# A change to a kernel

A Trainium2 kernel in Tile. Each change is traced through the code before it is run; then its result is given, and at the end why.

## The inputs

From the reference program:

~~~python
D_MODEL = 1024
BATCH = 1
SEQ = 1024
DEPTH = 1
GRID_W = 64
CTX_LEN = 256
S5_WIDTH = D_MODEL // 2
S5_GROUP = 16
S5_GROUPS = S5_WIDTH // S5_GROUP
S5_STATE = 64
CONV_WIDTH = D_MODEL - S5_WIDTH
CONV_K = 31
MIX_WIDTH = S5_WIDTH + CONV_WIDTH
IN_COLS = S5_WIDTH + 2 * CONV_WIDTH
D_FF = 4 * D_MODEL
EPS_RMS = 1e-6
EPS_LN = 1e-5
DT_MIN = 1e-3
DT_MAX = 1e-1
kernel_name = "hybrid_s5_conformer_prefix_dit_block"
_drawn_inputs = setup_inputs
def setup_inputs(seed: int = 0) -> dict:
    key = jax.random.key(seed)
    ks = jax.random.split(key, 26)
    f32 = jnp.float32
    G, P, H = S5_GROUPS, S5_STATE, S5_GROUP
    def nrm(k, shape, scale):
        return jax.random.normal(k, shape, f32) * scale
    return {
        'x': nrm(ks[0], (BATCH, SEQ, D_MODEL), 1.0),
        'c': nrm(ks[1], (BATCH, D_MODEL), 1.0),
        'ctx': nrm(ks[2], (BATCH, CTX_LEN, D_MODEL), 1.0),
        'c_ctx': nrm(ks[3], (D_MODEL,), 1.0),
        'ada_w': nrm(ks[4], (DEPTH, D_MODEL, 6 * D_MODEL), 0.5 * D_MODEL ** -0.5),
        'ada_b': nrm(ks[5], (DEPTH, 6 * D_MODEL), 0.01),
        'norm1_g': 1.0 + nrm(ks[6], (DEPTH, D_MODEL), 0.02),
        'w_in': nrm(ks[7], (DEPTH, D_MODEL, IN_COLS), D_MODEL ** -0.5),
        's5_lam_re': -0.5 + nrm(ks[8], (DEPTH, 2, G, P), 0.01),
        's5_lam_im': jnp.pi * jnp.arange(P, dtype=f32) + nrm(ks[9], (DEPTH, 2, G, P), 0.01),
        's5_log_dt': jax.random.uniform(ks[10], (DEPTH, 2, G), f32, math.log(DT_MIN), math.log(DT_MAX)),
        's5_b_re': nrm(ks[11], (DEPTH, 2, G, P, H), (2 * H) ** -0.5),
        's5_b_im': nrm(ks[12], (DEPTH, 2, G, P, H), (2 * H) ** -0.5),
        's5_c_re': nrm(ks[13], (DEPTH, 2, G, H, P), P ** -0.5),
        's5_c_im': nrm(ks[14], (DEPTH, 2, G, H, P), P ** -0.5),
        's5_d': nrm(ks[15], (DEPTH, G, H), 1.0),
        's5_w_glu': nrm(ks[16], (DEPTH, S5_WIDTH, S5_WIDTH), S5_WIDTH ** -0.5),
        'conv_w': nrm(ks[17], (DEPTH, CONV_K, CONV_WIDTH), CONV_K ** -0.5),
        'conv_b': nrm(ks[18], (DEPTH, CONV_WIDTH), 0.01),
        'conv_ln_g': 1.0 + nrm(ks[19], (DEPTH, CONV_WIDTH), 0.02),
        'conv_ln_b': nrm(ks[20], (DEPTH, CONV_WIDTH), 0.01),
        'w_out': nrm(ks[21], (DEPTH, MIX_WIDTH, D_MODEL), MIX_WIDTH ** -0.5),
        'norm2_g': 1.0 + nrm(ks[22], (DEPTH, D_MODEL), 0.02),
        'mlp_w1': nrm(ks[23], (DEPTH, D_MODEL, D_FF), D_MODEL ** -0.5),
        'mlp_w2': nrm(ks[24], (DEPTH, D_FF, D_MODEL), D_FF ** -0.5),
        'final_g': 1.0 + nrm(ks[25], (D_MODEL,), 0.02),
    }
def setup_inputs(seed=0):
    import zlib
    import numpy as np
    out = dict(_drawn_inputs(seed))
    spreads = {}
    factors = {'ctx': 64.0,
     'c_ctx': 64.0,
     'ada_b': 3.626,
     'norm1_g': 8.0,
     's5_lam_re': 64.0,
     's5_lam_im': 34.824,
     's5_log_dt': 41.904,
     's5_b_re': 48.48,
     's5_b_im': 49.656,
     's5_c_re': 49.048,
     's5_c_im': 49.4,
     'conv_b': 30.375,
     'conv_ln_g': 30.072,
     'conv_ln_b': 58.818,
     'norm2_g': 5.96,
     'final_g': 7.992}
    for name, (base, spread) in spreads.items():
        noise = np.random.default_rng([zlib.crc32(name.encode()), seed]).standard_normal(out[name].shape)
        drawn = base * np.exp(spread * noise) if base else spread * noise
        out[name] = __import__('jax').numpy.asarray(drawn.astype(out[name].dtype))
    for name, factor in factors.items():
        out[name] = (out[name] * factor).astype(out[name].dtype)
    return out
~~~

## The kernel

This version passes the check below. Parts that the changes do not touch are left out, as marked.

~~~python
from contextlib import ExitStack
import concourse.bass as bass
import concourse.tile as tile
from concourse import mybir
from concourse._compat import with_exitstack
F32 = mybir.dt.float32
F32R = mybir.dt.float32r
I32 = mybir.dt.int32
ENG = mybir.EngineType
AF = mybir.ActivationFunctionType
ALU = mybir.AluOpType
P = 128
PSUM = bass.MemoryType.PSUM
DRAM = bass.MemoryType.DRAM
MUL, ADD, SUB = ALU.mult, ALU.add, ALU.subtract
TWO_PI = 6.283185307179586
C1 = 6.28125
C2 = 4058.0 / 2097152.0
C3 = TWO_PI - C1 - C2
MAGIC = 12582912.0
SM_CV, SM_AB1, SM_AB2, SM_N1, SM_N2, SM_NF, SM_CB, SM_LG, SM_LB = 0, 16, 32, 64, 72, 80, 88, 92, 96
SM_LR, SM_LI, SM_LD, SM_J = 100, 132, 164, 196
NSM = 222
NCC, NV, NX, NH, NG, NP_, NWP, NSL, NTP, NGT, NU, NSQ, T_AHEAD, DS = 4, 12, 10, 21, 12, 6, 12, 34, 3, 3, 3, 6, 2, 2048
NBC, NSI = 2, 2
L_S5, L_SP, L_CV, L_AD, L_OS, L_N1 = 20000, 20000, 20000, 20000, 50000, 50000
N1_ORD = "S0 S1 U0 S2 U1 L0 S3 U2 L1 A0 U3 L2 A1 L3 A2 B0 A3 B1 C0 D0 C1 D1 B2 C2 D2 B3 C3 D3 E0 F0 G0 H0 E1 F1 G1 H1 E2 F2 G2 H2 E3 F3 G3 H3"
ZO = "z2 c3 g0 v0 g1 v1 t0 l3 g2 v2 t1 g3 v3 t2 t3"
S_ORD, S_ORD2 = "0x1w2w3yc", "x0wABw1CD2EF3GHyzabcdefghijklmnop"
EAs = "SSVSSSVSSVSVSVSV"
ECs = "SVSVSVSV"
W_KINDS = ("w", "gate", "w", "tp", "w", "w", "cb", "w", "gate", "w", "w", "tp", "w", "gate", "w", "w", "cb", "w", "tp", "w")
R_KINDS = "sshshshs"
T_KINDS = "hhhc"
@with_exitstack
def hybrid_block_kernel(
    ctx: ExitStack,
    tc: tile.TileContext,
    xP, ctxP, xN, sm, cbc, ident, ada1, ada2, w_in, bc, dsk, w_glu, toep, w_out, w1, w2, out,
):
    nc = tc.nc
    V, S, G, T = nc.vector, nc.scalar, nc.gpsimd, nc.tensor
    def pool(name, bufs=1, space=None):
        kw = {} if space is None else {"space": space}
        return tc.tile_pool(name=name, bufs=bufs, **kw)
    def lane(offset):
        def deco(fn):
            def run(*a, **k):
                with tc.high_priority(offset):
                    return fn(*a, **k)
            return run
        return deco
    cst = ctx.enter_context(pool("cst"))
    wp = ctx.enter_context(pool("wp"))
    big = ctx.enter_context(pool("big"))
# ... lines 56 to 58 left out
    def mm_bank(shape=(P, 512), name="mm"):
        return psA.tile(list(shape), F32, tag="mm", bufs=4, name=name)
    def sp_bank(shape=(P, 512), name="sp"):
        return psB.tile(list(shape), F32, tag="sp", bufs=4, name=name)
    def slot(name, dt=F32):
        return big.tile([P, 512], dt, tag="s", bufs=NSL, name=name)
    def wtile(name, dt=F32):
        return wp.tile([P, 4, P], dt, tag="w", bufs=NWP, name=name)
    def wh(name, dt=F32):
        return hslot(name, dt).rearrange("p (k n) -> p k n", k=4)
    def wslot(name, dt=F32):
        return slot(name, dt).rearrange("p (k n) -> p k n", k=4)
    def low(t, h, l):
        S.activation(h, t, AF.Copy)
        V.tensor_tensor(l, t, h.bitcast(F32), op=SUB)
        return l
    class Weights:
        def __init__(self):
            self.src, self.raw, self.parts = [], {}, {}
            self.loaded = self.split = 0
# ... lines 79 to 81 left out
        def load(self, n, eng=G):
            while self.loaded < min(n, len(self.src)):
# ... lines 84 to 86 left out
                for k0 in range(0, k, 4):
                    t = wtile(f"wr{i}_{k0}")
# ... lines 89 to 91 left out
        def split_to(self, n):
            while self.split < min(n, self.loaded):
                i = self.split
                self.parts[i] = []
                for q, raw in enumerate(self.raw.pop(i)):
                    hi, lo = ((mk or wtile)(f"w{n}{i}_{q}", F32R) for n, mk in zip("hl", self.src[i][2:]))
# ... lines 98 to 108 left out
    def mm3(ps, w, xs):
        n = len(xs)
        for i, ((a, b), (xh, xl)) in enumerate(zip(w, xs)):
            T.matmul(ps, a, xh, start=i == 0, stop=False)
            T.matmul(ps, a, xl, start=False, stop=False)
            T.matmul(ps, b, xh, start=False, stop=i == n - 1)
    smt = cst.tile([P, NSM], F32)
    nc.sync.dma_start(out=smt, in_=sm)
    idt = cst.tile([P, P], F32)
    nc.sync.dma_start(out=idt, in_=ident)
    ones = cst.tile([P, P], F32)
    V.memset(ones, 1.0)
    nhalf = cst.tile([P, 1], F32)
    V.memset(nhalf, -0.5)
    pin = cst.tile([P, 1], F32)
    S.activation(pin, nhalf, AF.Silu)
    zl = cst.tile([1, P], mybir.dt.bfloat16)
    V.memset(zl, 0.0)
    zr = cst.tile([1, 512], mybir.dt.bfloat16)
    V.memset(zr, 0.0)
    nquart = cst.tile([P, 1], F32)
    V.memset(nquart, -0.25)
    eps_r = cst.tile([P, 1], F32)
    V.memset(eps_r, 1e-6)
    nhpi = cst.tile([P, 1], F32)
    V.memset(nhpi, -1.5707963)
    hpi = cst.tile([P, 1], F32)
    V.memset(hpi, 1.5707963)
    mod1 = cst.tile([P, 16, 2], F32)
    g1c = cst.tile([P, 2, 8], F32)
    m2c = cst.tile([P, 32], F32)
    g2c = cst.tile([P, 8], F32)
    class Sums:
        def __init__(self, atmp, tmp, n, name):
            self.atmp, self.tmp, self.n, self.name, self.acc = atmp, tmp, n, name, None
        def add(self, t):
            q = (self.tmp if self.acc is not None else self.atmp)(f"sq{self.name}")[:, :self.n]
            S.activation(q, t, AF.Square)
            if self.acc is None:
                self.acc = q
            else:
                V.tensor_tensor(self.acc, self.acc, q, op=ADD)
    def rsqrt_steps(v, y, t, E):
        E.tensor_scalar(y.bitcast(I32), v.bitcast(I32), -0.5, 1597463007.0, op0=MUL, op1=ADD)
        for _ in range(3 if E is V else 0):
            E.tensor_tensor(t, v, y, op=MUL)
            E.scalar_tensor_tensor(t, t, -0.5, y, op0=MUL, op1=MUL)
            E.scalar_tensor_tensor(y, t, 1.5, y, op0=ADD, op1=MUL)
        if E is V:
            return
        E.tensor_scalar(v, v, -0.5, None, op0=MUL)
        for _ in range(3):
            E.tensor_tensor(t, y, y, op=MUL)
            E.tensor_tensor(t, t, v, op=MUL)
            E.tensor_scalar(t, t, 1.5, None, op0=ADD)
            E.tensor_tensor(y, y, t, op=MUL)
    def inv_rms(accs, scale, eps, name, bank=sp_bank, E=G):
        rt = cst.tile([P, 3, 12], F32, tag="rt", bufs=3, name="rt" + name)
        b, ns = 0, []
        for j, a in enumerate(accs):
# ... lines 169 to 178 left out
        for j, n in enumerate(ns):
            rp = bank(name=f"rp{name}{j}")
# ... lines 181 to 186 left out
    def c4(name, dt=F32):
        return cc_p.tile([P, 1024], dt, tag="q", bufs=NCC, name=name)
    def gt_(name):
        return cc_p.tile([P, 512], F32, tag="gate", bufs=NGT, name=name)
# ... lines 191 to 193 left out
    def x2(name, dt=F32):
# ... lines 195 to 218 left out
    def split(t, name, mk, scale=1.0):
        h, l = mk(name + "h", F32R), mk(name + "l", F32R)
        S.activation(h, t, AF.Copy, scale=scale)
# ... lines 222 to 226 left out
    class Rows:
        def __init__(self, name, nb, E):
            self.name, self.nb, self.E, self.t = name, nb, E, []
            self.ss = cst.tile([P, 4, nb], F32, name=f"ss{name}")
# ... lines 231 to 292 left out
    LD = smt[:, SM_LD:SM_LD + NP]
# ... lines 294 to 297 left out
    def exp_parts(x):
        xc, kf, r, acc = reg(), reg(), reg(), reg()
        V.tensor_scalar(xc, x, 88.7, -104.0, op0=ALU.min, op1=ALU.max)
        V.tensor_scalar(kf, xc, 1.4426950408889634, MAGIC, op0=MUL, op1=ADD)
        V.tensor_scalar(kf, kf, MAGIC, None, op0=SUB)
# ... lines 303 to 309 left out
        V.tensor_scalar(k1, ki, 1, None, op0=ALU.arith_shift_right)
        V.tensor_tensor(k2, ki, k1, op=SUB)
# ... lines 312 to 316 left out
    p_, s1, s2 = exp_parts(LD)
    V.scalar_tensor_tensor(dt, p_, 1.0, s1, op0=ADD, op1=MUL)
    V.tensor_tensor(dt, dt, s2, op=MUL)
    ex = reg()
    V.tensor_tensor(ex, LR, dt, op=MUL)
    p_, s1, s2 = exp_parts(ex)
    mag, em1 = reg(), reg()
    V.tensor_tensor(s1, s1, s2, op=MUL)
    V.scalar_tensor_tensor(mag, p_, 1.0, s1, op0=ADD, op1=MUL)
    V.tensor_tensor(em1, p_, s1, op=MUL)
    V.scalar_tensor_tensor(em1, s1, -1.0, em1, op0=ADD, op1=ADD)
    th, nn, r2, rr = reg(), reg(), reg(), reg()
    V.tensor_tensor(th, LI, dt, op=MUL)
    V.tensor_scalar(nn, th, 1.0 / TWO_PI, MAGIC, op0=MUL, op1=ADD)
    V.tensor_scalar(nn, nn, MAGIC, None, op0=SUB)
# ... lines 332 to 335 left out
    sn, sh, cm1, are, aim = reg(), reg(), reg(), reg(), reg()
    S.activation(sn, rr, AF.Sin)
    S.activation(sh, rr, AF.Sin, scale=0.5)
    V.scalar_tensor_tensor(cm1, sh, -2.0, sh, op0=MUL, op1=MUL)
    V.scalar_tensor_tensor(are, cm1, 1.0, mag, op0=ADD, op1=MUL)
    V.tensor_tensor(aim, mag, sn, op=MUL)
    nre, den, t1, t2, fre, fim = reg(), reg(), reg(), reg(), reg(), reg()
    V.tensor_tensor(nre, mag, cm1, op=MUL)
    V.tensor_tensor(nre, nre, em1, op=ADD)
    V.tensor_tensor(den, LR, LR, op=MUL)
    V.tensor_tensor(t1, LI, LI, op=MUL)
    V.tensor_tensor(den, den, t1, op=ADD)
    V.reciprocal(den, den)
    V.tensor_tensor(t1, nre, LR, op=MUL)
    V.tensor_tensor(t2, aim, LI, op=MUL)
    V.tensor_tensor(t1, t1, t2, op=ADD)
    V.tensor_tensor(fre, t1, den, op=MUL)
    V.tensor_tensor(t1, aim, LR, op=MUL)
    V.tensor_tensor(t2, nre, LI, op=MUL)
    V.tensor_tensor(t1, t1, t2, op=SUB)
    V.tensor_tensor(fim, t1, den, op=MUL)
    r8 = tb_p.tile([P, NP], F32)
    V.tensor_tensor(r8, mag, mag, op=MUL)
    V.tensor_tensor(r8, r8, r8, op=MUL)
    V.tensor_tensor(r8, r8, r8, op=MUL)
    tu, t3, t4 = reg(), reg(), reg()
    K1 = 2608.0 / 2048.0
    K = 8.0 / TWO_PI
    V.tensor_scalar(t1, r2, 12288.0, 12288.0, op0=ADD, op1=SUB)
    V.tensor_tensor(t2, r2, t1, op=SUB)
    V.tensor_scalar(t3, t1, K1, None, op0=MUL)
    V.tensor_scalar(t4, t3, MAGIC, MAGIC, op0=ADD, op1=SUB)
    V.tensor_tensor(t3, t3, t4, op=SUB)
    V.tensor_scalar(t1, t1, K - K1, None, op0=MUL)
    V.scalar_tensor_tensor(t1, t2, K, t1, op0=MUL, op1=ADD)
    V.scalar_tensor_tensor(t1, nn, -C3 * K, t1, op0=MUL, op1=ADD)
    V.tensor_tensor(tu, t3, t1, op=ADD)
# ... lines 373 to 401 left out
        V.tensor_tensor(br, ar, ar, op=MUL)
        V.scalar_tensor_tensor(bi, ai, 2.0, ar.unsqueeze(1).to_broadcast([P, 2, NP]), op0=MUL, op1=MUL)
        V.tensor_tensor(br, br, t5, op=SUB)
# ... lines 405 to 410 left out
    def spread(src, n, d_rev, signs, nm):
        dst = tb_p.tile([P, 16, 2, 2, n], F32, name=nm)
        for d in range(2):
            h = slice(d * 64, d * 64 + 64)
            i = src[h, ::-1] if d == d_rev else src[h]
            S.activation(dst[h, :, 0], i.rearrange("p j (v g) -> p v g j", g=2), AF.Copy, scale=signs[0])
        S.activation(dst[:, :, 1], dst[:, :, 0], AF.Copy, scale=signs[0] * signs[1])
        return dst.rearrange("p v r g n -> p v (r g) n")
# ... lines 419 to 430 left out
    V.tensor_scalar(th_, tu, 3072.0, 3072.0, op0=ADD, op1=SUB)
    V.tensor_tensor(tl_, tu, th_, op=SUB)
# ... lines 433 to 439 left out
        V.tensor_tensor(pa, jb, th_.unsqueeze(1).to_broadcast(sh3), op=MUL)
        V.tensor_scalar(pb, pa, MAGIC, MAGIC, op0=ADD, op1=SUB)
        V.tensor_tensor(o, jb, tl_.unsqueeze(1).to_broadcast(sh3), op=MUL)
        V.tensor_tensor(pa, pa, pb, op=SUB)
        V.tensor_tensor(o, o, pa, op=ADD)
        V.tensor_scalar(pb, o, MAGIC, MAGIC, op0=ADD, op1=SUB)
        V.tensor_tensor(o, o, pb, op=SUB)
# ... lines 447 to 485 left out
    with tc.manual_schedule(engines={ENG.SP}), tc.high_priority():
# ... lines 487 to 504 left out
    def z_ctx(m):
# ... lines 506 to 511 left out
        z3 = zc[:, :256].rearrange("p (s c) -> p s c", c=32)
# ... lines 513 to 516 left out
        ps = mm_bank(name=f"z{m}_{hf}")
# ... lines 518 to 551 left out
        S.activation(q, q, AF.Abs, bias=nhalf)
        co = v25(f"co{u}")
        si = un.tile([P, 2, 640], F32, tag="si", bufs=NSI, name=f"si{u}")
        S.activation(co, q, AF.Sin, scale=6.283185, bias=nhpi)
        S.activation(f, f, AF.Abs, bias=nquart)
        S.activation(f, f, AF.Abs, bias=nhalf)
# ... lines 558 to 568 left out
        V.tensor_tensor(t, t, w, op=ADD)
# ... lines 570 to 576 left out
        ps = sp_bank((P, 4, P), f"tt{s}")
# ... lines 578 to 627 left out
    def s5_scan(s):
        u, e = divmod(s, 2)
        c0 = 2 * s
# ... lines 631 to 633 left out
        g2, w2 = gt.rearrange("p (r g) k -> p r (g k)", r=2), gw.rearrange("p (r k) -> p r k", r=2)
        V.tensor_tensor(w2, g2[:, ::-1], sin, op=MUL)
        V.tensor_tensor(g2, g2, cos, op=MUL)
        V.tensor_tensor(g2, g2, w2, op=ADD)
        for c in range(4):
            q = c0 + c % 2
            V.tensor_tensor_scan(
                gt[:, c], r8[:, q:q + 1].to_broadcast([P, 160]), gt[:, c], 0.0, op0=MUL, op1=ADD
            )
        gg[s] = gt, gw
    @lane(L_S5)
    def s5_x(s):
        cos, sin = (t.rearrange("p r (g k) -> p r g k", g=2)[:, :, :, 31:159] for t in ph.pop(s))
# ... lines 647 to 650 left out
        V.tensor_tensor(gt, gt, cos, op=MUL)
        x = x2(f"x{s}").rearrange("p (c k) -> p c k", k=P)
# ... lines 653 to 657 left out
    @lane(L_SP)
    def s5_yd(s):
        u, e = divmod(s, 2)
        if e == 0:
            yps[u] = sp_bank((P, 4, P), f"yp{u}")
            T.matmul(yps[u].rearrange("p g c -> p (g c)"), zl, zr, start=True, stop=False)
        yp, x, w = yps[u], gg.pop(s), wl.pop(s)
        for g in range(2):
            for r in range(2):
                c = 2 * r + g
                T.matmul(yp[:, 2 * e + g], w[:, c, 1:9].rearrange("p j h -> p (j h)"), x[:, c], start=False, stop=False)
        if e == 1:
            for g in range(4):
                T.matmul(yp[:, g], t1t[u][:, g], ut[u][:, g, 32:160], start=False, stop=g == 3)
    @lane(L_SP)
    def s5_y(u):
        m, half = divmod(u, 2)
        yp = yps.pop(u)
        ya = x2(f"ya{u}").rearrange("p (g c) -> p g c", c=P)
        ys = x2(f"ys{u}").rearrange("p (g c) -> p g c", c=P)
        S.activation(ys, yp, AF.Copy)
        S.activation(ya, yp, AF.Square, scale=0.044715 ** 0.5)
        V.scalar_tensor_tensor(ya, ya, 1.0, ys, op0=ADD, op1=MUL)
        S.activation(ya, ya, AF.Tanh, scale=0.7978845608028654)
        V.scalar_tensor_tensor(ys, ya, 1.0, ys, op0=ADD, op1=MUL)
# ... lines 683 to 685 left out
    gate, hct, hst = {}, {}, {}
    def cv_gate(m, hf):
# ... lines 688 to 691 left out
        pg = mm_bank(name=f"pg{m}_{hf}")
        mm3(pg, w, an[hf])
        gate[hf] = gt_(f"gate{m}_{hf}")
        with tc.high_priority(L_CV):
            S.activation(gate[hf], pg, AF.Tanh, scale=0.5)
    def cv_val(m, hf):
        i = wi[f"v{m}"]
        w = W.get(i)
        if hf == 0:
            W.ahead(i)
            hct[m] = c4(f"hc{m}")
        pv = mm_bank(name=f"pv{m}_{hf}")
        mm3(pv, w, an[hf])
        with tc.high_priority(L_CV):
            V.scalar_tensor_tensor(
                hct[m].rearrange("p (c s) -> p s c", s=8)[:, ::-1][:, hf * 4:hf * 4 + 4],
                gate[hf].rearrange("p (s c) -> p s c", c=P), 1.0, pv.rearrange("p (s c) -> p s c", c=P),
                op0=ADD, op1=MUL)
            if hf == 1:
                nc.sync.dma_start(out=Hd[m], in_=hct[m])
                hst[m] = c4(f"hs{m}").rearrange("p (b w) -> p b w", w=64)
                nc.sync.dma_start(out=hst[m], in_=Hd[m].rearrange("(b e) (r w) -> (e r) b w", e=8, w=64))
    @lane(L_CV)
    def cv_toep(m, hf):
        cp = mm_bank((P, 8, 64), f"cp{m}_{hf}")
        for q in range(2):
            tt = cc_p.tile([P, 4, P], F32, tag="tp", bufs=NTP, name=f"tp{m}_{hf}{q}")
            b0 = hf * 8 + q * 4
            G.dma_start(out=tt, in_=toep[:, m * 16 + b0:m * 16 + b0 + 4])
            for i in range(4):
                T.matmul(cp[:, q * 4 + i], tt[:, i], hst[m][:, b0 + i], start=True, stop=True)
        yc = gt_(f"yc{m}_{hf}").rearrange("p (b w) -> p b w", w=64)
        S.activation(yc, cp, AF.Copy, scale=0.5)
        nc.sync.dma_start(out=Cd[m].rearrange("(b e) r w -> (e r) b w", e=8)[:, hf * 8:hf * 8 + 8], in_=yc)
    cy = [[], []]
    @lane(L_CV)
    def cv_back(m):
        t = c4(f"cy{m}")
        nc.sync.dma_start(out=t, in_=Cd[m].rearrange("q r w -> q (r w)"))
        S.activation(t, t, AF.Identity, bias=smt[:, SM_CB + m:SM_CB + m + 1])
# ... lines 732 to 734 left out
    lst = cst.tile([P, 6, 8], F32)
    @lane(L_CV)
    def layer_norm():
        yt = []
        for j in range(8):
            hf, i = divmod(j, 4)
            ps = mm_bank(name=f"lt{j}")
            for m in range(4):
                T.transpose(ps[:, m * P:(m + 1) * P], cy[hf][m][:, i * P:(i + 1) * P], idt)
            t = slot(f"yt{j}")
            S.activation(t, ps, AF.Copy, accum_out=lst[:, 0, j:j + 1])
            yt.append(t)
            if i == 3:
                S.activation(lst[:, 1, j - 3:j + 1], lst[:, 0, j - 3:j + 1], AF.Copy, scale=-1.0 / 512.0)
                for b in range(j - 3, j + 1):
                    S.activation(slot(f"lq{b}"), yt[b], AF.Square, bias=lst[:, 1, b:b + 1], accum_out=lst[:, 2, b:b + 1])
        v, y, t = (lst[:, i] for i in (2, 3, 4))
        V.tensor_scalar(v, v, 1.0 / 512.0, 1e-5, op0=MUL, op1=ADD)
        rsqrt_steps(v, y, t, V)
        V.tensor_tensor(lst[:, 5], lst[:, 1], y, op=MUL)
        for j in range(8):
            S.activation(yt[j], yt[j], AF.Identity, scale=lst[:, 3, j:j + 1], bias=lst[:, 5, j:j + 1])
        for hf in range(2):
            for m in range(4):
                ps = mm_bank(name=f"lu{m}_{hf}")
                for i in range(4):
                    T.transpose(ps[:, i * P:(i + 1) * P], yt[hf * 4 + i][:, m * P:(m + 1) * P], idt)
                t, sgm = slot(f"lv{m}_{hf}"), slot(f"ls{m}_{hf}")
                S.activation(t, ps, AF.Identity, scale=smt[:, SM_LG + m:SM_LG + m + 1], bias=smt[:, SM_LB + m:SM_LB + m + 1])
                S.activation(sgm, t, AF.Tanh, scale=0.5)
                V.scalar_tensor_tensor(t, sgm, 1.0, t, op0=ADD, op1=MUL)
                if hf == 0 and m < 2:
                    cot[m] = [c4(f"co{m}{i}", F32R) for i in "hl"]
                mk = lambda nm, dt: cot[m]["hl".index(nm[-1])][:, hf * 512:hf * 512 + 512]
                co[hf].append(split(t, f"co{m}_{hf}", mk if m < 2 else slot, 0.5))
    m2h = cst.tile([P, 2, 32], F32)
    cb = []
    s5_done = []
# ... lines 773 to 778 stand in the diff
            return un.tile([P, 512], F32, tag="ad", bufs=2, name=name)
        else:
            tag, bufs = "cb", 2
        return cc_p.tile([P, 512], F32, tag=tag, bufs=bufs, name=name)
    def ada_start():
        for h in range(2):
            t = slot(f"cb{h}")
            u = adat(f"cbs{h}")
            nc.sync.dma_start(out=t, in_=cbc[:, h * 512:h * 512 + 512].to_broadcast([P, 512]))
            S.activation(u, t, AF.Tanh, scale=0.5)
            V.scalar_tensor_tensor(t, u, 1.0, t, op0=ADD, op1=MUL)
            cb.append(t)
    @lane(L_AD)
    def ada_row(j):
        for h in range(2):
            t = adat(f"adat{j}_{h}")
            nc.sync.dma_start(out=t, in_=ada2[j * P:(j + 1) * P, h * 512:h * 512 + 512])
            V.tensor_tensor_reduce(
                out=t, in0=t, in1=cb[h], scale=0.5, scalar=0.0, op0=MUL, op1=ADD, accum_out=m2h[:, h, j:j + 1]
            )
    @lane(L_AD)
    def ada_add(lo, hi):
        V.tensor_tensor(m2c[:, lo:hi], m2h[:, 0, lo:hi], m2h[:, 1, lo:hi], op=ADD)
        V.tensor_tensor(m2c[:, lo:hi], m2c[:, lo:hi], smt[:, SM_AB2 + lo:SM_AB2 + hi], op=ADD)
    adan = [0]
    def ada_to(n):
        if not cb:
            ada_start()
        while adan[0] < n:
            j = adan[0]
            ada_row(j)
            if j % 8 == 7:
                ada_add(j - 7, j + 1)
            adan[0] += 1
    hres = [[], []]
    def conv_out(m):
        ada_to(max(8, 16 + 1 * (m + 1)))
        w = W.get(woc[m])
        W.ahead(woc[m])
        for hf in range(2):
            hr = slot(f"hr{m}_{hf}")
            nc.sync.dma_start(out=hr, in_=xN[m * P:(m + 1) * P, hf * 512:hf * 512 + 512])
            ps = mm_bank(name=f"oc{m}_{hf}")
            mm3(ps, w, co[hf])
            V.scalar_tensor_tensor(hr, ps, m2c[:, m:m + 1], hr, op0=MUL, op1=ADD)
            hres[hf].append(hr)
    ge, gs_ = [], [[], []]
    def y_back(m):
        y = h4(f"y{m}")
        nc.sync.dma_start(out=y.rearrange("p (t c) -> p t c", c=P), in_=Yd[m].rearrange("(t h) g c -> (h g) t c", h=16))
# ... lines 829 to 831 left out
        S.activation(hv, y, AF.Copy)
        V.tensor_tensor(lv, y, hv.bitcast(F32), op=SUB)
# ... lines 834 to 851 left out
    def conv(m, q):
# ... lines 853 to 855 left out
        elif q == 1:
# ... lines 857 to 879 left out
    for j in range(16 + 1):
        at(77.57479582999213 + 16.160687282635273 * j, ada_to, j)
# ... lines 882 to 906 left out
    while tasks and tasks[0][0] <= end:
        tasks.pop(0)[2]()
# ... lines 909 to 911 left out
    def hslot(name, dt=F32):
        return hp.tile([P, 512], dt, tag="h", bufs=NH, name=name)
    def h4(name, dt=F32):
        return hp.tile([P, 1024], dt, tag="h4", bufs=NG, name=name)
    for m in range(4):
        y_back(m)
    for _, _, fn in tasks:
        fn()
    so = [[], []]
    for hf in range(2):
        for m in range(4):
# ... lines 923 to 925 left out
            ada_to(min(24, 16 + 8 * 1 + 0 * (4 * hf + m + 1)))
            t = hslot(f"sg{m}_{hf}")
            ps = mm_bank(name=f"gp{m}_{hf}")
            mm3(ps, W.get(wgl[m]), gs_[hf])
            S.activation(t, ps, AF.Tanh, scale=0.25)
            t3 = t.rearrange("p (c t) -> p c t", t=8)
            V.scalar_tensor_tensor(t3, t3, 1.0, ge[m][:, hf * 64:hf * 64 + 64], op0=ADD, op1=MUL)
            so[hf].append(split(t, f"so{m}_{hf}", hslot, 0.25))
    def pair_tile(p, name, dt=F32):
        return (wh if p == 1 and name[:2] not in ("s4", "a2") else wtile)(name, dt)
    A, PF = {}, {}
    def pair_load(p):
        A[p] = {}
        for r in range(2):
            for c in range(2):
                t = pair_tile(p, f"a{r + 1}{c + 1}_{p}")
                G.dma_start(out=t, in_=w1[2 * p + r][:, 4 * c:4 * c + 4])
                A[p][f"a{r + 1}{c + 1}"] = t
    def pair_sums(p):
        a = A[p]
        t = {n: pair_tile(p, f"{n}_{p}") for n in ("s1", "s2", "s3", "s4")}
        V.tensor_tensor(t["s1"], a["a21"], a["a22"], op=ADD)
        V.tensor_tensor(t["s2"], t["s1"], a["a11"], op=SUB)
        V.tensor_tensor(t["s3"], a["a21"], a["a11"], op=SUB)
        V.tensor_tensor(t["s4"], a["a12"], t["s2"], op=SUB)
        a.pop("a21")
        a.update(t)
    def pair_split(p, *ns):
        for n in ns:
            if p == 1 and n in ("a11", "a12"):
                h = wslot(f"{n}h_{p}", F32R)
            elif p < 2 and n in ("s1", "s4"):
                tag = {"s1": ("tp", NTP), "s4": ("cb", 2)}[n]
                h = cc_p.tile([P, 4, P], F32R, tag=tag[0], bufs=tag[1], name=f"{n}h_{p}")
            else:
                h = wtile(f"{n}h_{p}", F32R)
            l = low(A[p].pop(n), h, pair_tile(p, f"{n}l_{p}", F32R))
            PF[p, n] = [(h[:, k], l[:, k]) for k in range(4)]
    sums = [Sums(hslot, hslot, 512, f"h{hf}") for hf in range(2)]
    last = [[], []]
    def s5_out(m, hf):
# ... lines 967 to 969 left out
        ps = mm_bank(name=f"os{m}_{hf}")
        mm3(ps, W.get(wos[m]), so[hf])
        hr = hres[hf][m]
        with tc.high_priority(L_OS):
            V.scalar_tensor_tensor(hr, ps, m2c[:, m:m + 1], hr, op0=MUL, op1=ADD)
            if m < NSQ:
                sums[hf].add(hr)
            else:
                q = hslot(f"sql{m}_{hf}")
                S.activation(q, hr, AF.Square)
                last[hf].append(q)
    R = {n: [None] * 4 for n in ("b11", "b21", "b22", "t1", "t2", "t3", "t4")}
    raw = {}
    def unit(mk, name):
        u = mk(name, F32R)
        return u[:, 0:512], u[:, 512:1024]
    def gains(hf):
        return inv_rms([[sums[hf].acc] + last[hf]], 1.0 / 1024.0, eps_r, f"n{hf}", E=V)[0]
    def modded(k, hf, rp, t):
        V.scalar_tensor_tensor(t, hres[hf][k], g2c[:, k:k + 1], rp, op0=MUL, op1=MUL)
        S.activation(t, t, AF.Identity, bias=m2c[:, 8 + k:9 + k])
    @lane(L_CV)
    def norm2_0():
        rp = gains(0)
        for k in range(8):
            raw[k] = t = slot(f"r{k}")
            modded(k, 0, rp, t)
            h, l = unit(h4, f"b{k}_0")
            R["b11" if k < 4 else "b21"][k % 4] = (h, low(t, h, l))
    def norm2_1():
        rp = gains(1)
        K4 = range(4)
        h3, l3 = zip(*(unit(h4, f"t3_{k}") for k in K4))
        h2, l2 = zip(*(unit(c4, f"b22_{k}") for k in K4))
        G2, S2 = ([v[:, k:k + 1] for k in range(8)] for v in (g2c, m2c[:, 8:16]))
        t3, t1h, t2, d2, t2h, t4h = ({} for _ in range(6))
        def lo(n, k, l, t, h):
            V.tensor_tensor(l, t, h.bitcast(F32), op=SUB)
            R[n][k] = (h, l)
        def step(n, k):
            if n == "S":
                t3[k] = hslot(f"t3_{k}")
                V.scalar_tensor_tensor(t3[k], hres[1][k], G2[k], rp, op0=MUL, op1=MUL)
            elif n == "U":
                V.scalar_tensor_tensor(raw[k], t3[k], S2[k], raw[k], op0=ADD, op1=SUB)
                t1h[k] = slot(f"t1h_{k}", F32R)
                S.activation(t1h[k], raw[k], AF.Copy)
            elif n == "L":
                lo("t1", k, slot(f"t1l_{k}", F32R), raw[k], t1h[k])
            elif n == "A":
                t2[k] = hslot(f"b22_{k}")
                modded(4 + k, 1, rp, t2[k])
                S.activation(h2[k], t2[k], AF.Copy)
            elif n == "B":
                d2[k], t2h[k] = hslot(f"t2_{k}"), hslot(f"t2h_{k}", F32R)
                V.tensor_tensor(d2[k], t2[k], raw[k], op=SUB)
                S.activation(t2h[k], d2[k], AF.Copy)
            elif n == "C":
                V.scalar_tensor_tensor(t3[k], t3[k], S2[k], t2[k], op0=ADD, op1=SUB)
                S.activation(h3[k], t3[k], AF.Copy)
            elif n == "D":
                lo("b22", k, l2[k], t2[k], h2[k])
            elif n == "E":
                V.tensor_tensor(raw[4 + k], raw[4 + k], d2[k], op=SUB)
                t4h[k] = slot(f"t4h_{k}", F32R)
                S.activation(t4h[k], raw[4 + k], AF.Copy)
            elif n == "F":
                lo("t2", k, hslot(f"t2l_{k}", F32R), d2[k], t2h[k])
            elif n == "G":
                lo("t3", k, l3[k], t3[k], h3[k])
            else:
                lo("t4", k, slot(f"t4l_{k}", F32R), raw[4 + k], t4h[k])
        for o in N1_ORD.split():
            step(o[0], int(o[1]))
    NPR = 16
    uu, Td = {}, {}
    RHS = {"a11": "b11", "a12": "b21", "s1": "t1", "s2": "t2", "s3": "t3", "s4": "b22", "a22": "t4"}
    def prod(p, n):
        ps = (sp_bank if p % 2 else mm_bank)(name=f"m1_{p}_{n}")
        mm3(ps, PF.pop((p, n)), R[RHS[n]])
        return ps
    def total(p, name, t, ps, old=None):
        o = hslot(f"{name}_{p}") if old is None else old
        V.tensor_tensor(o, t, ps, op=ADD)
        return o
    def square(p, f, hf, t):
        S.activation(t, t, AF.Relu)
        S.activation(t, t, AF.Square)
        uu[p, f, hf] = t
    def keep(p, n, t):
        Td[p, n] = dr.tile([P, 512], F32, name=f"T{n}_{p}")
        nc.sync.dma_start(out=Td[p, n], in_=t)
    def operands(p):
        b11, b12, b21, b22 = (uu.pop((p, f, hf)) for f in range(2) for hf in range(2))
        t1 = hslot(f"ut1_{p}")
        V.tensor_tensor(t1, b12, b11, op=SUB)
        keep(p, "b11", b11)
        V.tensor_tensor(b12, b12, b22, op=SUB)
        t2 = hslot(f"ut2_{p}")
        V.tensor_tensor(t2, b22, t1, op=SUB)
        t4 = hslot(f"ut4_{p}")
        V.tensor_tensor(t4, b21, t2, op=SUB)
        for n, t in (("t1", t1), ("b22", b22), ("t3", b12), ("t2", t2), ("b21", b21), ("t4", t4)):
            keep(p, n, t)
    c0, c1, c2, c3, c4_ = {}, {}, {}, {}, {}
    def p_a11(p):
        ps = prod(p, "a11")
        c1[p] = hslot(f"c1_{p}")
        S.activation(c1[p], ps, AF.Copy)
    def p_a12(p, first=False):
        ps = prod(p, "a12")
        if first:
            c0[p] = total(p, "c0", c1[p], ps)
        else:
            t = c1.pop(p)
            square(p, 0, 0, total(p, "", t, ps, t))
    def p_s2(p, first=True):
        ps = prod(p, "s2")
        c2[p] = total(p, "c2", c1[p], ps, c1.pop(p) if first else None)
    def p_s1(p, ps=None):
        ps = ps or prod(p, "s1")
        c3[p] = total(p, "c3", c2[p], ps)
        c4_[p] = ps
    def p_s3(p):
        ps = prod(p, "s3")
        t = total(p, "", c2[p], ps, c2[p])
        c4_[p] = total(p, "c4", t, c4_[p])
        square(p, 1, 1, c4_.pop(p))
    def p_s4(p, ps=None):
        ps = ps or prod(p, "s4")
        t = c3.pop(p)
        square(p, 0, 1, total(p, "", t, ps, t))
    def p_a22(p):
        ps = prod(p, "a22")
        t = c2.pop(p)
        square(p, 1, 0, total(p, "", t, ps, t))
        operands(p)
    pair_load(0)
    for m in range(8):
        ada_to(min(24, adan[0] + 1))
        s5_out(m, 0)
    ada_to(24)
    V.scalar_tensor_tensor(g2c, m2c[:, 16:24], 1.0, smt[:, SM_N2:SM_N2 + 8], op0=ADD, op1=MUL)
    norm2_0()
    pair_load(1)
    pair_sums(0)
    pair_split(0, "a11", "a12")
    pair_sums(1)
    for m in range(8):
        s5_out(m, 1)
    pair_split(1, "a11", "a12")
    for p in range(2):
        p_a11(p)
        p_a12(p, True)
    for p in range(2):
        pair_split(p, "s1", "s4")
    with tc.manual_schedule(engines={ENG.DVE}), tc.high_priority(L_N1):
        norm2_1()
    ps1 = [prod(p, "s1") for p in range(2)]
    ps4 = [prod(p, "s4") for p in range(2)]
    for p in range(2):
        pair_split(p, "s2")
        p_s2(p)
        p_s1(p, ps1[p])
    for p in range(2):
        pair_split(p, "s3")
        p_s3(p)
    square(0, 0, 0, c0.pop(0))
    p_s4(0, ps4[0])
    pair_split(0, "a22")
    p_a22(0)
    pair_load(2)
    square(1, 0, 0, c0.pop(1))
    pair_split(1, "a22")
    p_s4(1, ps4[1])
    p_a22(1)
    pair_sums(2)
    pair_split(2, "a11")
    N_ORD = ("a22", "s1", "s3", "s2", "a11", "s4", "a12")
    UPD = {"a22": ((1, 0),), "s1": ((0, 1), (1, 1)), "s3": ((1, 1), (1, 0)), "s2": ((0, 1), (1, 1), (1, 0)),
           "a11": ((0, 1), (1, 1), (1, 0), (0, 0)), "s4": ((0, 1),), "a12": ((0, 0),)}
    raws, wf, stage, TT = {}, {}, {}, {}
    cnt = {"raw": 0, "w": 0, "t": 0}
    def turns(key, kinds):
        cnt[key] += 1
        return kinds[cnt[key] % len(kinds)]
    def w_tile(name):
        k = turns("w", W_KINDS)
        if k == "w":
            return wtile(name, F32R)
        return cc_p.tile([P, 4, P], F32R, tag=k, bufs={"gate": NGT, "tp": NTP, "cb": 2}[k], name=name)
    def r_load(u, q, j, kinds=None):
        for b in range(2):
            t = {"s": slot, "h": hslot}[turns("raw", kinds or R_KINDS)](f"r{q}_{u}_{j}_{b}").rearrange("p (k n) -> p k n", k=4)
            G.dma_start(out=t, in_=w2[2 * u + b, j, ("a11", "a12", "a21", "a22").index(q)])
            raws[u, q, j, b] = t
    def r_sum(u, n, j):
        for b in range(2):
            g = lambda q: raws[u, q, j, b]
            if n == "s1":
                t = raws.pop((u, "a22", j, b))
                V.tensor_tensor(t, g("a21"), t, op=ADD)
            elif n == "s3":
                t = raws.pop((u, "a21", j, b))
                V.tensor_tensor(t, t, g("a11"), op=SUB)
            elif n == "s2":
                t = raws.pop((u, "s1", j, b))
                V.tensor_tensor(t, t, g("a11"), op=SUB)
            elif n == "s4":
                t = raws.pop((u, "s2", j, b))
                V.tensor_tensor(t, g("a12"), t, op=SUB)
# ... lines 1181 to 1190 left out
    def t_load(u, n, k):
        t = stage[u, n, k] = slot(f"t{n}_{u}_{k}")
        nc.sync.dma_start(out=t, in_=Td[8 * u + k, RHS[n]])
    def t_split(u, n, k):
        h, l = unit(h4 if turns("t", T_KINDS) == "h" else c4, f"T{n}_{u}_{k}")
        low(stage.pop((u, n, k)), h, l)
# ... lines 1197 to 1199 left out
    for u in range(2):
        for q, st in (("a22", 7 * u - 2), ("a21", 7 * u - 1), ("a11", 7 * u), ("a12", 7 * u + 2)):
# ... lines 1202 to 1211 left out
            r_sum(*X[x + 3])
        if x >= 0:
            for a in T_SEQ[2 * x + 8:2 * x + 10]:
                t_split(*a)
        if x >= 0 and x + 2 < len(X):
            w_split(*X[x + 2])
    def upd(m, hf, ps, lo=0, hi=512):
        t = hres[hf][m][:, lo:hi]
        V.scalar_tensor_tensor(t, ps, m2c[:, 24 + m:25 + m], t, op0=MUL, op1=ADD)
    def second(x):
        u, n, j = X[x]
        ps = (sp_bank if x % 2 else mm_bank)(name=f"m2_{u}_{n}_{j}")
        mm3(ps, wf.pop((u, n, j)), TT[u, n])
        for r, hf in UPD[n]:
            upd(2 * j + r, hf, ps)
    for p in range(2, NPR - 1):
        if p > 3:
            ada_to(min(32, 21 + p))
        p_a11(p)
        pair_split(p, "s2", "s1")
        p_s2(p, False)
        pair_split(p, "s3")
        p_s1(p)
        pair_load(p + 1)
        p_s3(p)
        pair_split(p, "a12", "s4")
        p_a12(p)
        pair_split(p, "a22")
        p_s4(p)
        pair_sums(p + 1)
        p_a22(p)
        pair_split(p + 1, "a11")
        if p == NPR - 2:
            pair_split(p + 1, "a12")
    p = NPR - 1
    pair_split(p, "s2", "s1")
    p_a11(p)
    pair_split(p, "s3")
    for k in range(2):
        t_load(*T_SEQ[k])
    p_a12(p, True)
    square(p, 0, 0, c0.pop(p))
    pair_split(p, "s4")
# ... lines 1255 to 1257 left out
    p_s2(p)
    pair_split(p, "a22")
    r_load(0, "a22", 0, "h")
    r_load(0, "a22", 1, "h")
# ... lines 1262 to 1264 left out
    p_s1(p)
    r_load(0, "a22", 2, "h")
    r_load(0, "a22", 3, "h")
# ... lines 1268 to 1270 left out
    p_s3(p)
# ... lines 1272 to 1276 left out
    p_s4(p)
# ... lines 1278 to 1282 left out
    p_a22(p)
    class Final:
        def __init__(self, name, hf, lo, hi, n):
            self.name, self.hf, self.cols, self.n = name, hf, slice(lo, hi), n
            self.w, self.acc, self.last, self.k = hi - lo, None, [], 0
        def add(self, m):
            q = hslot(f"fq{self.name}_{m}")[:, :self.w]
            S.activation(q, hres[self.hf][m][:, self.cols], AF.Square)
            if self.k >= self.n:
                self.last.append(q)
            elif self.acc is None:
                self.acc = q
            else:
                V.tensor_tensor(self.acc, self.acc, q, op=ADD)
            self.k += 1
        def sums(self):
            b = self.w // P
            rt = cst.tile([P, 3, 12], F32, tag="rt", bufs=3, name=f"rtf{self.name}")
            self.r = [rt[:, i, :b] for i in range(3)]
            ps = mm_bank(name=f"ssf{self.name}")[:, :b]
            a = [self.acc] + self.last
            for i in range(b):
                for k, t in enumerate(a):
                    T.matmul(ps[:, i:i + 1], t[:, i * P:(i + 1) * P], ones[:, 0:1], start=k == 0, stop=k == len(a) - 1)
            S.activation(self.r[0], ps, AF.Identity, scale=1.0 / 1024.0, bias=eps_r)
        def root(self):
            rsqrt_steps(*self.r, V)
        def spread(self):
            self.rp = mm_bank(name=f"rpf{self.name}")[:, :self.w]
            for i in range(self.w // P):
                T.matmul(self.rp[:, i * P:(i + 1) * P], self.r[1][:, i:i + 1].to_broadcast([P, P]), idt, start=True, stop=True)
        def out(self, lo=0, hi=8):
            for k in range(lo, hi):
                t = hres[self.hf][k][:, self.cols]
                V.scalar_tensor_tensor(t, t, smt[:, SM_NF + k:SM_NF + k + 1], self.rp, op0=MUL, op1=MUL)
# ... lines 1318 to 1325 left out
    def end(m, f):
        ps = sp_bank(name=f"m2_l{m}_{f.name}")[:, :f.w]
# ... lines 1328 to 1333 left out
    for f in (fa, fb):
        f.acc = fo.acc[:, f.cols]
    for m in range(6):
        fh.add(m)
    with tc.manual_schedule(engines={ENG.PE, ENG.DVE}):
# ... lines 1339 to 1343 left out
        fh.sums()
        fa.add(2)
        fh.root()
        end(4, fa)
        fh.spread()
# ... lines 1349 to 1353 left out
        fa.sums()
        fb.add(0)
        fa.root()
        fh.out(3, 6)
        end(2, fb)
        fa.spread()
# ... lines 1360 to 1367 left out
        fb.sums()
        fb.root()
        fa.out(5, 8)
        fb.spread()
# ... lines 1372 to 1403 left out
    tiles = lambda w, k: np.asarray(w).reshape(k, 128, -1, 128).transpose(2, 1, 0, 3)
# ... lines 1405 to 1421 left out
    a["w1"] = tiles(np.asarray(mlp_w1)[0], 8)
# ... lines 1423 to 1447 left out
~~~

## The check

Each version is built for the chip and then run in the instruction-level simulator with its race detector on. The run must end, and the outputs must be finite and agree with the reference within bounds. A version can fail by a data race, a semaphore race, a deadlock, NaN or inf, wrong values, a read of memory that it has not written, or a refusal by the build. The simulator fills memory that was never written with NaN and refuses most reads of bytes that still belong to an earlier tile. Tile gives a tile its slot at its first write; tiles of one tag take their slots in the order in which the code first writes them, while other ready work may be reordered; a deadlock over slots is found when the kernel is built.

## Change 1, to the kernel above

~~~diff
--- before.py
+++ after.py
@@ -773,6 +773,8 @@
     ring = [0]
     def adat(name):
         ring[0] += 1
+        if adan[0] >= 24:
+            return wtile(name).rearrange("p k n -> p (k n)")
         if s5_done:
             tag, bufs = (("cb", 2), ("gate", NGT))[ring[0] % 2]
         elif ring[0] % 4 < 2:
~~~

### Trace

1. The diff has one hunk, in `adat`. While `adan[0] >= 24`, it returns `wtile(name).rearrange("p k n -> p (k n)")`, a 512-column view of a `[P, 4, P]` F32 tile of pool `wp`, tag `w`, `bufs=NWP` = 12. Such rows took tags `cb` or `gate` before. No PSUM, hand-written semaphore or output index is touched.

2. Which rows take the branch? `ada_to` calls `ada_row(j)` with `j = adan[0]` and increments afterwards, so row j sees `adan[0] == j`. Rows 0 to 23 keep the old path: the calls in `conv_out` reach at most `16 + 1 * (7 + 1)` = 24, and the later ones are capped by `min(24, ...)`. Rows 24 to 31 come from `ada_to(min(32, 21 + p))` under `if p > 3`. p=4 asks for 25 (row 24), p=7 for 28 (row 27), p=11 for 32 (row 31), and p=12 to 14 add nothing. Each trip adds one row, hence two `w` tiles.

3. Is `adan` bound when `adat` reads it? `adan = [0]` stands after the definition of `adat`, but `adat` is reached only through `ada_start` and `ada_row`, both called by `ada_to`, which itself reads `adan`. The closure cell is filled before any call.

4. Shape and legality. `[P, 4, P]` with k and n merged is contiguous: 512 F32, 2048 bytes per partition. The DMA source `ada2[j * P:(j + 1) * P, h * 512:h * 512 + 512]` is [128, 512], and `cb[h]` is a `slot` of [P, 512]. The `tensor_tensor_reduce` has all tensors in SBUF from partition 0, in F32. The DMA fills all 512 columns before the reduce reads them, so no stale byte is read. `wtile` is already used for F32 raws and F32R parts, so mixed dtypes in a slot are not new.

5. Can tag `w` run out of slots? For p >= 2 every `pair_tile` and every `h` of `pair_split` is a `wtile`. At the top of trip p, after `pair_sums(p)` and `pair_split(p, "a11")`, the live tiles are raw a12, a22, s1, s2, s3, s4 (6) and a11 h, l (2): 8. The ada row brings that to 10 at most, even with both halves alive.

6. The rest of trip 4, with the ada tiles released after their reduces: `p_a11` leaves 6. Splitting s2 peaks at 8 and leaves 7; s1 peaks at 9 and leaves 8. `p_s2` leaves 6, splitting s3 peaks at 8 and leaves 7, and `p_s1` leaves 5. `pair_load(5)` gives 9 and `p_s3` 7. Splitting a12 peaks at 9 and leaves 8, s4 peaks at 10 and leaves 9. `p_a12` leaves 7, splitting a22 peaks at 9 and leaves 8, `p_s4` leaves 6. `pair_sums(5)` peaks at 10 and leaves 9, `p_a22` leaves 7, splitting a11 of pair 5 peaks at 9 and leaves 8. That is the starting state again, so trips 7 and 11 are alike. The maximum is 10 of 12.

7. Could `@lane(L_AD)` hoist a row into a slot cycle? First writes within tag `w` follow code order, so row 24's DMA cannot take a slot ahead of pair 4's a11 parts. Its release needs only the sync DMA, `cb[h]` and its own reduce, none of which needs a later `w` tile. The earliest pending instruction in code order therefore always finds a slot. The loop is outside the `manual_schedule` blocks, so no fixed engine order closes a cycle here.

8. Is slot reuse ordered? A recycled slot may last have been read by TensorE matmuls or VectorE and is now written by a sync DMA. Tile tracks the tile's accesses through the view and emits the waits; nothing here bypasses that. The next `w` tenant waits for the reduce likewise.

9. Do the values survive? `accum_out=m2h[:, h, j:j + 1]` is unchanged, and row 31 triggers `ada_add(24, 32)`, ahead of `upd`, which reads `m2c[:, 24 + m:25 + m]`. The `cb` and `gate` tags only lose tenants, and `w_tile` still takes them by its own `turns` counter, independent of `ring`.

10. The weights of the earlier class also use `w`, but their printed consumers, `conv_out`, the glu loop and `s5_out` among them, come before p=4. Lines 79 to 108 are partly left out; nothing printed keeps such a part alive later.

11. Forecast: no fault was found. The riskiest new access is the sync DMA into a recycled `w` slot, closed by `bufs=NWP` = 12 against 10 live and by Tile's tracked release. A pass is expected.

Verdict before the run: it passes the check (chance of passing: 90 in 100).

### Result

The version deadlocked.

~~~text
DeadlockException: Deadlock detected!
Tile t4l_3_4739 (needed by I-4740, InstTensorTensor from kernel.py::1009) is waiting for a slot of tag 's' of pool 'big' (bufs=34); all of that tag's slots are held by cb0_1602, cb1_1607, hr0_0_3006, hr0_1_3022, hr1_0_3101, hr1_1_3117, hr2_0_3175, hr2_1_3191, hr3_0_3269, hr3_1_3285, hr4_0_3343, hr4_1_3359, hr5_0_3405, hr5_1_3421, hr6_0_3512, hr6_1_3528, hr7_0_3558, hr7_1_3574, r7_4342, t1h_0_4642, t1h_1_4647, t1h_2_4654, t1h_3_4663, t1l_0_4649, t1l_1_4656, t1l_2_4665, t1l_3_4671, t4h_0_4710, t4h_1_4718, t4h_2_4726, t4h_3_4734, t4l_0_4715, t4l_1_4723, t4l_2_4731.
Tile a11l_2_4987 (needed by I-4989, InstTensorTensor from kernel.py::73) is waiting for a slot of tag 'w' of pool 'wp' (bufs=12); all of that tag's slots are held by a11_2_4924, a11h_2_4986, a12_2_4926, a22_2_4930, a22h_0_4883, a22h_1_4934, a22l_0_4884, a22l_1_4935, s1_2_4978, s2_2_4979, s3_2_4980, s4_2_4981.
If the tiles on a line above must be live at the same time, raise bufs= for their tag or give some of them another tag.
  line 1445, in kernel: with _tile.TileContext(nc, schedule_with_timeline_sim=True) as tc:
~~~

## Trying a fix

Tag `s` is full at `t4l_3`: 2 `cb` tiles, 16 `hr`, `r7`, 8 t1 parts, 4 `t4h`, 3 `t4l` make 34. `r7` feeds that very subtraction, so 35 slots are needed unless `cb0` and `cb1` go. They live until row 31's reduce. The hunk's `return wtile(...)` queues rows 24 to 31 behind pair 2 in tag `w`. There `a11l_2` waits on 12 tiles, among them four a22 parts, whose products need `R["t4"]`, hence `t4l_3`: a cycle. Before, those rows took no `w` slot and could be hoisted. A repair must place these rows ahead of the a22 splits in `w` order. Just before `norm2_1` only 7 `w` tiles stay live: a22, s2, s3, s1l, s4l of pair 0, a22 and s4l of pair 1.

~~~diff
--- before.py
+++ after.py
@@ -1126,4 +1126,5 @@
     for p in range(2):
         pair_split(p, "s1", "s4")
+    ada_to(32)
     with tc.manual_schedule(engines={ENG.DVE}), tc.high_priority(L_N1):
         norm2_1()
@@ -1228,6 +1229,4 @@
             upd(2 * j + r, hf, ps)
     for p in range(2, NPR - 1):
-        if p > 3:
-            ada_to(min(32, 21 + p))
         p_a11(p)
         pair_split(p, "s2", "s1")
~~~

Rows 24 to 31 keep their `w` tiles, now at most 9 live of 12 at that place, and none waits for a t4 part. Both `cb` slots then come free before `t4l_3`, which leaves 33 needed in tag `s`. The values are unchanged: `ada_add(24, 32)` still precedes `upd`. The remaining risk is an order of VectorE work, around the manually scheduled block, that holds a row's reduce back; the rows stand before that block, so this weighs little. Chance of passing: 86 in 100.

The patched version passed the check.

The pass confirms the cycle and the cure: rows 24 to 31 keep their `w` tiles and release `cb0` and `cb1` before `t4l_3`; the patched version was not run on a chip. "A repair must place these rows ahead" is too strong: another tag with room in `t = slot(f"cb{h}")`, which was not tried, would also free two `s` slots. The count of 9 holds for one row at a time: loads of later rows may run ahead and fill all 12 slots, which the rows' own reduces then free. Given up is the spread of these rows over trips 4 to 11. The deleted calls, not tested alone, would have added no row.

## Why change 1 failed

The rule comes from the section on the check, the code and the message: a slot is freed only after its tile's last use, read or write, and tiles of one tag are first written in code order. Before the change, the late rows likely used tags `cb` and `gate`. Their `cb` slots came free with the `s4` products, whose right side is `b22` and not `t4`, so the rows could run early.

On a chip. The build stops while the instructions are being ordered, so no program exists and nothing reaches a chip.

The trace in hindsight. Step 7 went wrong in its conclusion. It says rightly that a row's release needs "only the sync DMA, `cb[h]` and its own reduce", but then that "the earliest pending instruction in code order therefore always finds a slot". It treated `cb[h]` as an input and never asked which slot it holds: `t = slot(f"cb{h}")` is tag `s`. The earliest pending tile, `t4l_3`, was blocked by `cb0` and `cb1`, whose last readers come later in the code.

Steps 5 and 6 counted `w` in the steady trips, and those counts hold. They skipped the start-up, where the a22 parts of pairs 0 and 1 lie beside pair 2's tiles. Step 11 is wrong to call the risk closed by 10 live tiles: in the message all 12 are held.

Step 9's "only lose tenants" looked at what the old tags gain and missed what the rows lose: the chance to run before step `H3` of `norm2_1`. The patched version gives that back by placing the rows before `norm2_1` in code order.

To carry over. When a tile moves to another tag, list the other tiles its consumer reads and when their slots are now freed. Then count those slots' tag where it is fullest, and check that the new tag's code-order queue does not wait on that same place.
